# A change to a kernel

A Trainium2 kernel in raw Bass. Each change is traced through the code before it is run; then its result is given, and at the end why.

## The inputs

From the reference program:

~~~python
D_MODEL = 1024
BATCH = 1
SEQ = 256
DEPTH = 2
DEC_BATCH = 8
DEC_SEQ = 1
PAST_LEN = 256
PAGE_SIZE = 128
N_A_LAYERS = DEPTH // 2
N_B_LAYERS = DEPTH - N_A_LAYERS
N_DENSE = (DEPTH + 1) // 2
N_MOE = DEPTH // 2
GLA_HEADS = 4
GLA_KEY_DIM = D_MODEL // 2
GLA_VAL_DIM = D_MODEL
GLA_DK = GLA_KEY_DIM // GLA_HEADS
GLA_DV = GLA_VAL_DIM // GLA_HEADS
GLA_GATE_RANK = 16
GLA_GATE_NORM = 16.0
GLA_CHUNK = 64
GLA_IN_DIM = 2 * GLA_KEY_DIM + 2 * GLA_VAL_DIM + GLA_GATE_RANK
SB_HEADS = 16
SB_HEAD_DIM = D_MODEL // SB_HEADS
SB_QBLOCK = 128
SB_BIAS_INIT = -7.0
D_FF = 2816
N_EXPERTS = 8
TOP_K = 2
D_FF_EXPERT = 3584
EPS = 1e-6
kernel_name = "yoco_gla_stickbreaking_adaln_decoder_step"
~~~

The reference program's inputs, by name, type and shape:

~~~text
x_prompt: float32 [1, 256, 1024]
x_sample: float32 [8, 1, 1024]
cache_k: float32 [20, 128, 16, 64]
cache_v: float32 [20, 128, 16, 64]
state_gla: float32 [1, 8, 4, 128, 256]
page_table: int32 [8, 2]
c_prompt: float32 [1, 1024]
c_sample: float32 [8, 1024]
ada_w: float32 [2, 1024, 6144]
ada_b: float32 [2, 6144]
norm_mix: float32 [2, 1024]
norm_ffn: float32 [2, 1024]
gla_w_in: float32 [1, 1024, 3088]
gla_w_gate2: float32 [1, 16, 512]
gla_b_gate: float32 [1, 512]
gla_norm: float32 [1, 256]
gla_w_out: float32 [1, 1024, 1024]
kv_norm: float32 [1024]
kv_ada_w: float32 [1024, 2048]
kv_ada_b: float32 [2048]
kv_w: float32 [1024, 2048]
sb_w_q: float32 [1, 1024, 1024]
sb_b: float32 [1, 16]
sb_w_out: float32 [1, 1024, 1024]
ffn_w_gate_up: float32 [1, 1024, 5632]
ffn_w_down: float32 [1, 2816, 1024]
moe_w_router: float32 [1, 1024, 8]
moe_b_router: float32 [1, 8]
moe_w_gate_up: float32 [1, 8, 1024, 7168]
moe_w_down: float32 [1, 8, 3584, 1024]
final_norm: float32 [1024]
final_ada_w: float32 [1024, 2048]
final_ada_b: float32 [2048]
~~~

## The kernel

This version passes the check below. Parts that the changes do not touch are left out, as marked.

~~~python
from contextlib import ExitStack
import concourse.bass as bass
from concourse import mybir
ALU = mybir.AluOpType
ACT = mybir.ActivationFunctionType
AX = mybir.AxisListType
F32 = mybir.dt.float32
F32R = mybir.dt.float32r
U32 = mybir.dt.uint32
I32 = mybir.dt.int32
P = 128
D = 1024
KC = D // P
TP = 256
NB = 8
T = TP + NB
TT = 3
TOK = [P, P, NB]
NC9 = 1 + NB
STRIP = 32
STRIPS = P // STRIP
GH, DK, DV, C = 4, 128, 256, 64
# ... lines 23 to 25 left out
SH, SD = 16, 64
PAGES = 2
FF, FE, NE = 2816, 3584, 8
FFC, FEC = FF // P, FE // P
DOWN_ROWS = -(-FFC // KC)
# ... lines 31 to 34 left out
RING = 3
UNITS = 4
QUART = 1024
# ... lines 38 to 46 stand in the diff
IN_OF = {MIX0: IN_GLA, FFN0: IN_FFN, MIX1: IN_Q, KV: IN_KV}
SHORT, SHORT_IN = list(IN_OF), list(IN_OF.values())
LONG_NO = {MIX0: 0, FFN1: 1, FINAL: 2}
ROOT_NO = {MIX0: 0, FFN0: 1, MIX1: 2, FFN1: 3, FINAL: 4}
SHIFT = {MIX0: 0, FFN0: 24, KV: 96, MIX1: 48, FFN1: 72, FINAL: 112}
SCALE = {MIX0: 8, FFN0: 32, KV: 104, MIX1: 56, FFN1: 80, FINAL: 120}
GAIN = {MIX0: 0, FFN0: 16, KV: 32, MIX1: 8, FFN1: 24, FINAL: 40}
GATE = {MIX0: 16, FFN0: 40, MIX1: 64, FFN1: 88}
# ... lines 55 to 61 left out
ADA_BANKS = [[banks for start, banks in ADA_GROUPS if start <= i][-1][i % 2] for i in range(len(ADA_ORDER))]
# ... lines 63 to 73 left out
SLOT_AT, BEFORE = [], []
for tile in STREAM:
    SLOT_AT.append(SLOT_AT[TILE_AT[STAYS[tile]]] if tile in STAYS else (SLOT_AT[-1] + 1) % RING if SLOT_AT else 0)
    BEFORE.append(max((n for n, s in enumerate(SLOT_AT[:-1]) if s == SLOT_AT[-1]), default=None))
# ... lines 78 to 91 stand in the diff
UNIT_AT = {t: 4 * n for n, t in enumerate(SPLIT)}
# ... lines 93 to 108 left out
def build(nc, A, O, cap=0):
    y_prompt, y_sample, k_prompt, v_prompt, gla_prompt, k_sample, v_sample, gla_sample = O
    ctx = ExitStack()
    with ctx:
        def sb(name, shape, dt=F32):
            return ctx.enter_context(nc.sbuf_tensor(name, shape, dt))
        def sem(name):
            return ctx.enter_context(nc.semaphore(name))
# ... lines 117 to 119 left out
        stage = ExitStack()
# ... lines 121 to 123 left out
        stage = ExitStack()
        e_ring = [stage.enter_context(nc.sbuf_tensor(f"e_ring{i}", [P, TILE], F32)) for i in range(2)]
# ... lines 126 to 139 left out
        ident = sb("ident", [P, P])
        ones = sb("ones", [P, P])
        neg_after = sb("neg_after", [P, P])
        before = sb("before", [P, P])
# ... lines 144 to 152 left out
        psum = ctx.enter_context(nc.psum_tensor("psum", [P, 8 * 512], F32))
        pb = [psum[:, i * 512:(i + 1) * 512] for i in range(8)]
        stages = ctx.enter_context(ExitStack())
        def st_sb(stage, name, shape, dt=F32):
            return stage.enter_context(nc.sbuf_tensor(name, shape, dt))
        hh = st_sb(stages, "hh", [P, KC, T], F32R)
        hl = st_sb(stages, "hl", [P, KC, T], F32R)
        stage = ExitStack()
# ... lines 161 to 163 left out
        def piece(at, shape, work=work):
# ... lines 165 to 173 left out
        crow, at = piece(0, [NC9, D])
        csilu, at = piece(at, [NC9, D])
        at = 0
        la, at = piece(at, [P, GH, T])
# ... lines 178 to 182 left out
        cum, at = piece(at, [P, 32, HALF])
        qd, at = piece(at, [P, 32, HALF])
        kd, at = piece(at, [P, 32, HALF])
        qo, at = piece(at, [P, 16, HALF])
        ko, at = piece(at, [P, 16, HALF])
        qe, at = piece(at, [P, GH, TP])
        dec, at = piece(at, [P, 16])
# ... lines 190 to 192 left out
        rT, at = piece(at, [GR, T])
        ktok, at = piece(at, [P, 2, GH * DK])
        st, at = piece(at, [P, 8, C])
# ... lines 196 to 199 left out
        k_rows, at = piece(at, [P, NB, DK])
        restart, _ = piece(at, [P, TP])
        rows_kv, at = piece(at, [P, 3 * P])
        ss_o, at = piece(at, [P, 2 * GH + 1])
# ... lines 204 to 211 left out
        stage = ExitStack()
# ... lines 213 to 217 left out
        stage = ExitStack()
        kvq = st_sb(stage, "kvq", [P, 24, T])
        work3 = st_sb(stage, "work3", [P, WORK3])
        kvtok, at = piece(0, [P, TT, 2 * D], work3)
        q_row, at = piece(at, [P, D], work3)
        q_rows = [h[:].rearrange("p k t -> p (k t)")[:, i * D:(i + 1) * D] for i in range(2)] + [q_row]
        p_buf, at = piece(at, [P, 2, 2, 384], work3)
        l_buf, at = piece(at, [P, 2, 2, 384], work3)
        zs, at = piece(at, [P, PAGES, NB, STRIP], work3)
        ls, at = piece(at, [P, PAGES, NB, SH], work3)
        own_v, at = piece(at, [P, 8, SD], work3)
        qs_tok, at = piece(at, [NB, D], work3)
        own, at = piece(at, [P, 8], work3)
        sel_own, at = piece(at, [P, STRIPS], work3)
# ... lines 232 to 244 left out
        stage = ExitStack()
# ... lines 246 to 267 left out
        e_ring += [st_sb(stage, "e_ring2", [P, TILE])] + [ring[slot] for slot in OLD_SLOTS]
        gathered = ExitStack()
        x_tok = st_sb(gathered, "x_tok", [P, 2, D])
# ... lines 271 to 280 stand in the diff
        square_sum = st_sb(gathered, "square_sum", [P, 2])
        squares_s = st_sb(gathered, "squares_s", [P, NB])
        gathered.close()
        last_kept = y_g[0:KC, 0:3 * P]
        back = [ring[0][:, t * 2 * D:(t + 1) * 2 * D].rearrange("p (c d) -> p c d", c=2) for t in range(2)]
# ... lines 286 to 292 stand in the diff
        stage.close()
        def sel(b):
            return ident[0:NB, b:b + 1].to_broadcast([NB, P])
        S = {}
# ... lines 297 to 318 left out
              "tile_used", "xe_turned", "xe_act_kept", "xe_dve_kept", "gate_up_kept", "e_silu", "turned",
# ... lines 320 to 343 left out
        lands, count = [], [0] * RING
# ... lines 345 to 347 left out
        e_loaded = new_loaded + [loaded[slot] for slot in OLD_SLOTS]
        E_LAND0 = [16 * 2, 16 * TT, 1] + [count[slot] for slot in OLD_SLOTS]
# ... lines 350 to 357 left out
        def quarter(raw, kind, j, ks=4):
# ... lines 359 to 363 left out
        def unit(v, kind, n, ks=4):
# ... lines 365 to 382 left out
        def landed(eng, kind, i):
# ... lines 384 to 394 stand in the diff
        def rows(w, lo, n, c0=0, c1=D):
            return w[lo:lo + n * P, c0:c1].rearrange("(k p) c -> p k c", p=P)
        @block.sync
        def _(eng):
# ... lines 399 to 401 left out
            for n, (kind, i) in enumerate(STREAM):
                dst, landing = ring[SLOT_AT[n]], loaded[SLOT_AT[n]]
# ... lines 404 to 409 left out
                if kind in ("k_cache", "v_cache"):
                    cache = A["cache_k" if kind == "k_cache" else "cache_v"].rearrange("n s h d -> n s (h d)")
                    for j in range(4):
                        b, page = 2 * i + j // 2, j % 2
                        eng.dma_start(dst[:, j * D:(j + 1) * D], cache[pages[b, page]]).then_inc(landing, 16)
                    continue
                c = i * 512
                if kind == "ada":
# ... lines 418 to 420 left out
                    eng.dma_start(cols8(dst), rows(w, 0, KC, c, c + 512)).then_inc(landing, 16)
# ... lines 422 to 426 left out
                elif kind == "ffn_down":
                    half, r = i // DOWN_ROWS, i % DOWN_ROWS
                    k = chunks_of(kind, i)
                    eng.dma_start(cols8(dst)[:, 0:k, :], rows(A["ffn_w_down"][0], r * D, k, half * 512,
                                                              half * 512 + 512)).then_inc(landing, 16)
                else:
                    w = {"gla_in": A["gla_w_in"][0], "gla_out": A["gla_w_out"][0], "kv": A["kv_w"],
                         "sb_q": A["sb_w_q"][0], "sb_out": A["sb_w_out"][0]}[kind]
# ... lines 435 to 454 stand in the diff
                if j >= E_RING - RING:
# ... lines 456 to 470 stand in the diff
            eng.memset(ones[:], 1.0).then_inc(S["consts"], 1)
            eng.memset(ident[:], 0.0).then_inc(S["consts"], 1)
            eng.memset(neg_ones[:], -1.0).then_inc(S["consts"], 1)
            eng.wait_ge(S["consts"], 3)
            eng.affine_select(out=ident[:], in_=ident[:], compare_op=ALU.not_equal, fill=1.0, base=0,
# ... lines 476 to 512 left out
            src = A["state_gla"][0].rearrange("b h k v -> b k h v")
            dst = gla_sample[0].rearrange("b h k v -> b k h v")
# ... lines 515 to 533 left out
            for g in range(STRIPS):
                lo, at0 = g * STRIP, g % 2 * 2 + g // 2
# ... lines 536 to 568 left out
            def expert_rows(e):
                eng.indirect_dma_start(xe_rows[:], None, h_rows,
# ... lines 571 to 579 stand in the diff
            eng.wait_ge(S["most_ready"], 1)
            busiest = eng.value_load(most[0:1, 0:1], min_val=0, max_val=T)
            with eng.If(busiest <= cap):
# ... lines 583 to 585 left out
                eng.wait_ge(S["rows_placed"], 5)
                eng.wait_ge(S["xe_turned"], 2)
                expert_rows(1)
                eng.nop().then_inc(S["y_kept_free"], 1)
                for e in range(NE):
# ... lines 591 to 593 left out
                    eng.wait_ge(S["y_e_kept"], e + 1)
                    send_outputs(expert_out[e * CAP:(e + 1) * CAP, :], y_e)
                    eng.wait_ge(S["y_g_kept"], e + 1)
                    send_outputs(expert_gated[e * CAP:(e + 1) * CAP, :], y_g)
                    eng.wait_ge(S["y_e_sent"], 64 * (e + 1))
                    if e < NE - 1:
                        eng.nop().then_inc(S["y_kept_free"], 1)
                eng.wait_ge(S["tile_used"], NE * PER_E)
# ... lines 602 to 616 left out
        def _(eng):
# ... lines 618 to 702 left out
            def free_bank(n):
                if n >= 4:
                    who, value = empt[n - 4]
# ... lines 706 to 919 left out
            def later_sums(g):
# ... lines 921 to 925 left out
                for a in range(2):
                    last = eng.matmul(pb[2 * (g % 2) + a][:, 256:384], neg_ones[:], lg[:, a, P:2 * P], start=False, stop=True,
                                      skip_group_check=True)
                last.then_inc(S["rc_done"], 1)
            def values(g):
# ... lines 931 to 933 left out
                to = [pb[4][a * SD:(a + 1) * SD, 0:TP] for a in range(2)]
# ... lines 935 to 1021 left out
            for t in range(TT):
                n = TOK[t]
                to = pb[5][0:n, t * NE:(t + 1) * NE]
# ... lines 1025 to 1037 left out
            eng.wait_ge(S["rows_placed"], 1)
# ... lines 1039 to 1041 left out
            for lo, hi, value in ((1, 4, 3), (4, NE, 4)):
                eng.wait_ge(S["rows_placed"], value)
# ... lines 1044 to 1049 left out
            with eng.If(busiest <= cap):
                eng.wait_ge(S["last_gains"], 1)
                for n, row in enumerate((mod[:, GATE[FFN1]:GATE[FFN1] + KC, 0], gain[:, FINAL, :, 0],
                                         mod[:, SHIFT[FINAL]:SHIFT[FINAL] + KC, 0])):
                    last = eng.transpose(pb[2][0:KC, n * P:(n + 1) * P], row, ident[:])
                last.then_inc(S["once_turned"], 1)
# ... lines 1056 to 1130 stand in the diff
                    t, a = i // 2, i % 2
                    for j in range(4):
                        last = eng.transpose(pb[i][:, j * P:(j + 1) * P], x[:, 4 * a + j, t * P:(t + 1) * P], ident[:])
# ... lines 1134 to 1147 left out
            with eng.Else():
                eng.wait_ge(S["expert_rows"], 16)
                eng.wait_ge(S["down_kept"], 1)
                for t in range(TT):
                    n = TOK[t]
                    last = eng.transpose(pb[4][0:NE, t * P:t * P + n], gate_tok[0:n, t, :], ident[0:n, 0:n])
                last.then_inc(S["gateT_done"], 1)
                eng.wait_ge(S["gateT_kept"], 1)
                for e in range(NE):
# ... lines 1157 to 1194 stand in the diff
                    if i == 0:
# ... lines 1196 to 1203 left out
        def _(eng):
# ... lines 1205 to 1209 left out
            def split(m, late=False):
# ... lines 1211 to 1213 left out
                ks = chunks_of(kind, i)
# ... lines 1215 to 1468 left out
            eng.copy(lg8[:], pb[4][0:NE, 0:T]).then_inc(S["lg_kept"], 1)
            def keep_h_tok(i):
                t, a = i // 2, i % 2
                eng.wait_ge(S["h_tok_turned"], i + 1)
                eng.copy(h_tok[0:TOK[t], t, a * 512:(a + 1) * 512], pb[6 + i % 2][0:TOK[t], :]).then_inc(S["h_tok_kept"], 1)
# ... lines 1474 to 1486 left out
            eng.preload_act_table_set("silu_and_others")
            eng.wait_ge(S["most_ready"], 1)
            busiest = eng.value_load(most[0:1, 0:1], min_val=0, max_val=T)
# ... lines 1490 to 1520 stand in the diff
                    eng.copy(x_tok[:, i // 2, i % 2 * 512:(i % 2 + 1) * 512], pb[i]).then_inc(S["once_kept"], 1)
# ... lines 1522 to 1536 left out
                link(eng.copy(y_e[0:NB, :], psum[0:NB, 5 * 512:7 * 512]))
                eng.dma_start(y_sample.rearrange("b s d -> (b s) d"), y_e[0:NB, :]).then_inc(S["y_stored"], 16)
            with eng.Else():
                eng.wait_ge(S["gateT_done"], 1)
                eng.copy(gateT[:], pb[4][0:NE, 0:T]).then_inc(S["gateT_kept"], 1)
# ... lines 1542 to 1551 stand in the diff
                    t, a = i // 2, i % 2
                    eng.wait_ge(S["y_turned"], i + 1)
                    eng.copy(ytok[0:TOK[t], t, a * 512:(a + 1) * 512], pb[4 + i % 2][0:TOK[t], :]).then_inc(S["y_kept"], 1)
        @block.vector
        def _(eng):
# ... lines 1557 to 1561 left out
            def split(m, late=False):
# ... lines 1563 to 1565 left out
                ks = chunks_of(kind, i)
# ... lines 1567 to 1569 left out
                eng.tensor_tensor(unit(w_lo, kind, m, ks), quarter(slot(kind, i), kind, m % 4, ks),
                                  unit(w_hi, kind, m, ks), ALU.subtract).then_inc(S["lo_ready"], 1)
# ... lines 1572 to 1578 left out
            def ada_add(i):
                o = ADA_ORDER[i]
                eng.wait_ge(S["ada_turned"], i + 1)
                to, got = mod[:, 4 * o:4 * o + 4, :], pb[ADA_BANKS[i]].rearrange("p (k g c) -> p k c g", k=4, c=STRIP)
# ... lines 1583 to 1604 left out
            def gain_half(a):
                ks = slice(4 * a, 4 * a + 4)
# ... lines 1607 to 1684 left out
            def add_to_x(got, k, gate, parted, value):
                xs, ts = x[:, k, TP:T], tmp8[:, k, :]
                eng.scalar_tensor_tensor(x[:, k, 0:TP], got[:, 0:TP], mod[:, gate + k, 0:1], x[:, k, 0:TP], ALU.mult, ALU.add)
                eng.tensor_tensor(ts, got[:, TP:T], mod[:, gate + k, 1:NC9], ALU.mult).then_inc(parted, 1)
                eng.wait_ge(parted, value)
                return eng.tensor_tensor(xs, xs, ts, ALU.add)
# ... lines 1691 to 1981 left out
            eng.tensor_copy(row_from[0:CAP, 0:1], pb[4][0:CAP, 0:1]).then_inc(S["rows_placed"], 1)
# ... lines 1983 to 1992 left out
            with eng.If(busiest <= cap):
# ... lines 1994 to 2004 left out
                link(eng.tensor_scalar(slot_sum[:], slot_sum[:], ELSEWHERE, None, ALU.add))
                eng.tensor_copy(row_back[:], slot_sum[:])
                eng.wait_ge(S["rows_found"], 2)
# ... lines 2008 to 2040 stand in the diff
                    link(eng.scalar_tensor_tensor(x_tok[:, t, :], back[t][:, 0, :], w1[:, t:t + 1], x_tok[:, t, :], ALU.mult, ALU.add))
# ... lines 2042 to 2063 left out
            with eng.Else():
                steps[0] = branched
                eng.tensor_tensor(gate_tok[:], hit[:], per_expert(w1[:, 0:TT]), ALU.mult)
# ... lines 2067 to 2093 stand in the diff
         (1, NB, GH, DK, DV)]
def kernel(**inputs):
# ... lines 2096 to 2105 left out
    outs = [nc.dram_tensor(f"out_{i}", s, F32, kind="ExternalOutput").ap() for i, s in enumerate(_OUTS)]
# ... lines 2107 to 2109 left out
~~~

## The check

Each version is built for the chip and then run in the instruction-level simulator with its race detector on. The run must end, and the outputs must be finite and agree with the reference within bounds. A version can fail by a data race, a semaphore race, a deadlock, NaN or inf, wrong values, a read of memory that it has not written, or a refusal by the build. The simulator fills memory that was never written with NaN and refuses most reads of bytes that still belong to an earlier tile.

## Change 1, to the kernel above

~~~diff
--- before.py
+++ after.py
@@ -38,9 +38,8 @@
 AHEAD = UNITS - 1
 CAP = 96
 ROUNDS = 3
-FULL, REST = 256, 128
+OUT = D // (ROUNDS + 1)
 E_RING = 6
-PAIR = 2
 TILE = 4096
 MIX0, FFN0, MIX1, KV, FFN1, FINAL = range(6)
 IN_GLA, IN_GLA_OUT, IN_FFN, IN_Q, IN_KV, IN_SB_OUT = range(6)
@@ -78,14 +77,14 @@
 BASE = SLOT_AT[-1] + 1
 OLD_SLOTS = [(BASE + j) % RING for j in range(RING)]
 LAST_IN = [max(n for n, s in enumerate(SLOT_AT) if s == slot) for slot in OLD_SLOTS]
-PER_E = 21
-PER_BODY = PAIR * PER_E
-UP_TILES = 14
-GROUPS = ((0, 4, FULL), (4, 4, FULL), (8, 4, FULL), (12, 2, REST))
-GROUP_CHUNKS = (8, 8, 8, 4)
-CHUNK0 = (0, 8, 16, 24)
-TURN_AT = {4: 0, 8: 1, 12: 2, 14: 3}
-ROWS_TURN_AT = 18
+HALVES = ((0, 512), (2048, 384))
+HALF_TILES = 4
+UP_TILES = 4 * HALF_TILES
+DOWN_CHUNKS = (4, 4, 4, 4, 3, 3, 3, 3)
+PER_E = UP_TILES + len(DOWN_CHUNKS)
+CHUNKS = ((0, 8), (8, 8), (16, 12))
+TURN_AT = {9: 0, 11: 1, 17: 2}
+ROWS_TURN_AT = 21
 WORK = 13 * 1024 + 96
 WORK3 = WORK - 3 * P - SH
 SPLIT = [t for t in STREAM if t[0] not in ("k_cache", "v_cache", "ada")]
@@ -271,10 +270,12 @@
         row_bc = st_sb(gathered, "row_bc", [P, 3, D])
         xe_rows = st_sb(gathered, "xe_rows", [CAP, D])
         xe = st_sb(gathered, "xe", [P, KC, CAP])
-        picks = st_sb(gathered, "picks", [P, NE * TT, CAP], F32R)
+        routing = ExitStack()
+        picks = st_sb(routing, "picks", [P, NE * TT, CAP], F32R)
+        routing.close()
         at = st_sb(gathered, "at", [P, FEC, CAP])
-        silu_e = st_sb(gathered, "silu_e", [P, ROUNDS * FULL])
-        act_e = st_sb(gathered, "act_e", [P, ROUNDS * FULL])
+        silu_e = st_sb(gathered, "silu_e", [P, ROUNDS * 512])
+        act_e = st_sb(gathered, "act_e", [P, ROUNDS * 512])
         y_e = st_sb(gathered, "y_e", [P, D])
         y_g = st_sb(gathered, "y_g", [P, D])
         gate_s = st_sb(gathered, "gate_s", [NB, 2, NB])
@@ -286,7 +287,6 @@
         back.append(ring[1][:, 0:2 * D].rearrange("p (c d) -> p c d", c=2))
         gate_bc = st_sb(stage, "gate_bc", [P, NE, T])
         gateT = st_sb(stage, "gateT", [NE, T])
-        silu_m = st_sb(stage, "silu_m", [P, 2, T])
         gated = st_sb(stage, "gated", [P, 2, T])
         act_m = st_sb(stage, "act_m", [P, FEC, T])
         ytok = st_sb(stage, "ytok", [P, TT, D])
@@ -384,11 +384,9 @@
             n = TILE_AT[kind, i]
             eng.wait_ge(loaded[SLOT_AT[n]], lands[n])
         def expert_landed(eng, it, j):
-            n = j % E_RING
-            eng.wait_ge(e_loaded[n], it * (PER_BODY // E_RING * 16) + (E_LAND0[n] + 16 * (j // E_RING + 1)))
+            eng.wait_ge(e_loaded[j % E_RING], it * (PER_E // E_RING * 16) + (E_LAND0[j % E_RING] + 16 * (j // E_RING + 1)))
         def expert_cols(j, k, lo, n):
-            i = j % PER_E
-            width = 512 if i in (12, 13) else D
+            width = 4 * HALVES[j // (2 * HALF_TILES)][1] if j < UP_TILES else D
             return e_ring[j % E_RING][:, k * width + lo:k * width + lo + n]
         def cols8(tile, n=512):
             return tile[:, 0:KC * n].rearrange("p (k c) -> p k c", k=KC)
@@ -435,20 +433,20 @@
                     eng.dma_start(cols8(dst), rows(w, 0, KC, c, c + 512)).then_inc(landing, 16)
             up, down = A["moe_w_gate_up"][0], A["moe_w_down"][0]
             def load(j, it):
-                e, i = j // PER_E, j % PER_E
-                dst = e_ring[j % E_RING]
-                expert = it * PAIR + e
-                if i < 12:
-                    s, half = i % 4 // 2, i % 2
-                    c = s * FE + i // 4 * D
-                    src = up[expert, half * 512:(half + 1) * 512, c:c + D].rearrange("(k p) c -> p k c", p=P)
-                elif i < UP_TILES:
-                    c = (i - 12) * FE + 3 * D
-                    return cols8(dst), up[expert, :, c:c + 512].rearrange("(k p) c -> p k c", p=P)
+                expert, i = it + j // PER_E, j % PER_E
+                if i < UP_TILES:
+                    lo, width = HALVES[i // (2 * HALF_TILES)]
+                    s, k = i % (2 * HALF_TILES) // HALF_TILES, i % HALF_TILES * 2
+                    n = 2
+                    c = s * FE + lo
+                    src = up[expert, k * P:(k + n) * P, c:c + 4 * width]
                 else:
-                    lo = (i - UP_TILES) * 512
-                    src = down[expert, lo:lo + 512, :].rearrange("(k p) c -> p k c", p=P)
-                return dst[:].rearrange("p (k c) -> p k c", k=4), src
+                    n = DOWN_CHUNKS[i - UP_TILES]
+                    lo = sum(DOWN_CHUNKS[:i - UP_TILES]) * P
+                    width = OUT
+                    src = down[expert, lo:lo + n * P, :]
+                return (e_ring[j % E_RING][:, 0:n * 4 * width].rearrange("p (k c) -> p k c", k=n),
+                        src.rearrange("(k p) c -> p k c", p=P))
             eng.wait_ge(S["kv_stored"], 16 * 6)
             eng.wait_ge(S["unit_used"], NU)
             for j in range(E_RING):
@@ -456,15 +454,15 @@
                     eng.wait_ge(*read_out(*STREAM[LAST_IN[j - (E_RING - RING)]]))
                 to, src = load(j, 0)
                 eng.dma_start(to, src).then_inc(e_loaded[j], 16)
-            with eng.Fori(0, NE // PAIR - 1) as it:
-                for j in range(E_RING, PER_BODY + E_RING):
+            with eng.Fori(0, NE - 1) as it:
+                for j in range(E_RING, PER_E + E_RING):
                     to, src = load(j, it)
-                    value = eng.snap(it * PER_BODY + (j - E_RING + 1))
+                    value = eng.snap(it * PER_E + (j - E_RING + 1))
                     eng.wait_ge(S["tile_used"], value)
                     eng.dma_start(to, src).then_inc(e_loaded[j % E_RING], 16)
-            for j in range(E_RING, PER_BODY):
-                to, src = load(j, NE // PAIR - 1)
-                eng.wait_ge(S["tile_used"], (NE // PAIR - 1) * PER_BODY + (j - E_RING + 1))
+            for j in range(E_RING, PER_E):
+                to, src = load(j, NE - 1)
+                eng.wait_ge(S["tile_used"], (NE - 1) * PER_E + (j - E_RING + 1))
                 eng.dma_start(to, src).then_inc(e_loaded[j % E_RING], 16)
         @block.gpsimd
         def _(eng):
@@ -571,9 +569,9 @@
                                        bass.IndirectOffsetOnAxis(row_from[0:CAP, e:e + 1], 0)).then_inc(S["expert_rows"], 16)
             def send_outputs(to, of):
                 to = to[:, :]
-                strip = of[CAP:P, 0:ROUNDS * FULL].rearrange("p (r c) -> p r c", r=ROUNDS)
-                eng.dma_start(to[:, 0:ROUNDS * FULL], of[0:CAP, 0:ROUNDS * FULL]).then_inc(S["y_e_sent"], 16)
-                eng.dma_start(to[:, ROUNDS * FULL:D].rearrange("(r p) c -> p r c", p=STRIP), strip).then_inc(S["y_e_sent"], 16)
+                strip = of[CAP:P, 0:ROUNDS * OUT].rearrange("p (r c) -> p r c", r=ROUNDS)
+                eng.dma_start(to[:, 0:ROUNDS * OUT], of[0:CAP, 0:ROUNDS * OUT]).then_inc(S["y_e_sent"], 16)
+                eng.dma_start(to[:, ROUNDS * OUT:D].rearrange("(r p) c -> p r c", p=STRIP), strip).then_inc(S["y_e_sent"], 16)
             eng.wait_ge(S["h_rows_sent"], 16 * TT)
             eng.wait_ge(S["rows_placed"], 2)
             expert_rows(0)
@@ -1056,75 +1054,76 @@
                 def turn_rows():
                     for a in range(2):
                         for k in range(4):
-                            last = eng.transpose(pb[a][:, k * CAP:(k + 1) * CAP], xe_rows[:, (4 * a + k) * P:(4 * a + k + 1) * P],
+                            last = eng.transpose(pb[3 + a][:, k * CAP:(k + 1) * CAP], xe_rows[:, (4 * a + k) * P:(4 * a + k + 1) * P],
                                                  ident[0:CAP, 0:CAP])
                         last.then_inc(S["xe_turned"], 1)
-                def turn(g):
-                    bank0, width = 3 * (g % 2), GROUPS[g][2]
-                    for c in range(GROUP_CHUNKS[g]):
-                        r, lo = c * P // width, c * P % width
-                        to = pb[bank0 + c // 4][:, c % 4 * CAP:(c % 4 + 1) * CAP]
+                def turn(part):
+                    lo, n = CHUNKS[part]
+                    bank0 = 0 if part == 2 else 6
+                    base, width = HALVES[lo // 16]
+                    for c in range(lo, lo + n):
+                        r, at0 = divmod(c * P - base, width)
+                        to = pb[bank0 + (c - lo) // 4][:, (c - lo) % 4 * CAP:((c - lo) % 4 + 1) * CAP]
                         if r < ROUNDS:
-                            last = eng.transpose(to, act_e[0:CAP, r * width + lo:r * width + lo + P], ident[0:CAP, 0:CAP])
+                            last = eng.transpose(to, act_e[0:CAP, r * width + at0:r * width + at0 + P], ident[0:CAP, 0:CAP])
                             continue
                         for s in range(ROUNDS):
-                            last = eng.transpose(to[:, s * STRIP:(s + 1) * STRIP], act_e[CAP:P, s * width + lo:s * width + lo + P],
+                            last = eng.transpose(to[:, s * STRIP:(s + 1) * STRIP], act_e[CAP:P, s * width + at0:s * width + at0 + P],
                                                  ident[CAP:P, CAP:P])
                     last.then_inc(S["turned"], 1)
                 def rounds(outs, tokens, j, k, width, first, stop, opens=(0, 1, 2)):
                     for r in range(ROUNDS):
                         start = first and r in opens
                         w, rest = expert_cols(j, k, r * width, width), expert_cols(j, k, ROUNDS * width, width)
-                        eng.matmul(outs[r][0:64, :], tokens[:, 0:64], w, start=start, stop=stop, skip_group_check=True)
-                        eng.matmul(outs[r][64:CAP, :], tokens[:, 64:CAP], w, start=start, stop=stop, skip_group_check=True)
+                        for g in range(ROUNDS):
+                            strip = slice(g * STRIP, (g + 1) * STRIP)
+                            eng.matmul(outs[r][strip, :], tokens[:, strip], w, start=start, stop=stop, skip_group_check=True)
                         last = eng.matmul(outs[r][CAP:P, :], tokens[:, r * STRIP:(r + 1) * STRIP], rest, start=start, stop=stop,
                                           skip_group_check=True)
                     return last
-                down_outs = [psum[:, (6 * 512 + r * FULL):(6 * 512 + (r + 1) * FULL)] for r in range(ROUNDS)]
+                down_outs = [psum[:, 6 * 512 + r * OUT:6 * 512 + (r + 1) * OUT] for r in range(ROUNDS)]
                 eng.wait_ge(S["expert_rows"], 16)
                 turn_rows()
                 eng.wait_ge(S["once_kept"], 1)
-                with eng.Fori(0, NE // PAIR) as it:
-                    for e in range(PAIR):
-                        def of(per, n):
-                            return it * (PAIR * per) + (e * per + n)
-                        eng.wait_ge(S["xe_act_kept"], of(1, 1))
-                        eng.wait_ge(S["xe_dve_kept"], of(1, 1))
-                        for i in range(PER_E):
-                            j = e * PER_E + i
-                            if i < UP_TILES:
-                                g = min(i // 4, 3)
-                                first, n_tiles, width = GROUPS[g]
-                                if i == first and g == 1:
-                                    eng.wait_ge(S["rows_placed"], 5)
-                                if i == first and g >= 2:
-                                    eng.wait_ge(S["at_act_kept"], of(4, g - 1))
-                                    eng.wait_ge(S["at_dve_kept"], of(3, g - 1))
-                                expert_landed(eng, it, j)
-                                s = (i - first) * 2 // n_tiles
-                                outs = [pb[3 * (g % 2) + r][:, s * FULL:s * FULL + width] for r in range(ROUNDS)]
-                                ks = range(KC) if n_tiles == 2 else range((i - first) % 2 * 4, (i - first) % 2 * 4 + 4)
-                                for n, k in enumerate(ks):
-                                    last = rounds(outs, xe[:, k, :], j, n, width, k == 0, k == KC - 1)
-                            else:
-                                i0 = i - UP_TILES
-                                if i0 == 0:
-                                    eng.wait_ge(S["y_kept_free"], of(1, 1))
-                                    eng.wait_ge(S["at_act_kept"], of(4, 3))
-                                    eng.wait_ge(S["at_dve_kept"], of(3, 3))
-                                if i0 == 6:
-                                    eng.wait_ge(S["at_act_kept"], of(4, 4))
-                                expert_landed(eng, it, j)
-                                for k in range(4):
-                                    c = 4 * i0 + k
-                                    last = rounds(down_outs, at[:, c, :], j, k, FULL, c == 0, c == FEC - 1, opens=(0, 2))
-                            last.then_inc(S["tile_used"], 1)
-                            if i in TURN_AT:
-                                eng.wait_ge(S["gate_up_kept"], of(4, TURN_AT[i] + 1))
-                                turn(TURN_AT[i])
-                            if i == ROWS_TURN_AT:
-                                eng.wait_ge(S["expert_rows"], it * (PAIR * 16) + (e * 16 + 32))
-                                turn_rows()
+                eng.wait_ge(S["rows_placed"], 5)
+                for e in range(NE):
+                    eng.wait_ge(S["xe_act_kept"], e + 1)
+                    eng.wait_ge(S["xe_dve_kept"], e + 1)
+                    for j in range(PER_E):
+                        if j < UP_TILES:
+                            half, s, tile = j // (2 * HALF_TILES), j % (2 * HALF_TILES) // HALF_TILES, j % HALF_TILES
+                            if tile == 0 and s == 0 and e + half >= 1:
+                                eng.wait_ge(S["e_silu"], 2 * e + half)
+                            if tile == 0 and s == 1 and e + half >= 1:
+                                eng.wait_ge(S["gate_up_kept"], 2 * e + half)
+                            expert_landed(eng, e, j)
+                            width = HALVES[half][1]
+                            outs = [pb[3 * s + r][:, 0:width] for r in range(ROUNDS)]
+                            for n in range(2):
+                                k = 2 * tile + n
+                                last = rounds(outs, xe[:, k, :], j, n, width, k == 0, k == KC - 1)
+                        else:
+                            i = j - UP_TILES
+                            if i in (0, 4):
+                                eng.wait_ge(S["at_act_kept"], 3 * e + 2 + i // 4)
+                                eng.wait_ge(S["at_dve_kept"], 3 * e + 2 + i // 4)
+                            expert_landed(eng, e, j)
+                            for k in range(DOWN_CHUNKS[i]):
+                                c = sum(DOWN_CHUNKS[:i]) + k
+                                last = rounds(down_outs, at[:, c, :], j, k, OUT, c == 0, c == FEC - 1, opens=(0, 2))
+                        last.then_inc(S["tile_used"], 1)
+                        if j in TURN_AT:
+                            part = TURN_AT[j]
+                            eng.wait_ge(S["gate_up_kept"], 2 * e + 1 + part // 2)
+                            if part == 0 and e >= 1:
+                                eng.wait_ge(S["y_e_kept"], e)
+                            if part == 1:
+                                eng.wait_ge(S["at_act_kept"], 3 * e + 1)
+                                eng.wait_ge(S["at_dve_kept"], 3 * e + 1)
+                            turn(part)
+                        if j == ROWS_TURN_AT:
+                            eng.wait_ge(S["expert_rows"], 16 * (e + 2))
+                            turn_rows()
                 eng.wait_ge(S["xe_act_kept"], NE + 1)
                 eng.wait_ge(S["xe_dve_kept"], NE + 1)
                 for i in range(4):
@@ -1157,38 +1156,34 @@
                     if e >= 2:
                         eng.wait_ge(S["gbc_kept"], e - 1)
                     eng.matmul(pb[6 + e % 2][:, 0:T], sel(e), gateT[:], start=True, stop=True).then_inc(S["gbc_done"], 1)
-                with eng.Fori(0, NE // PAIR) as it:
-                    for e in range(PAIR):
-                        def of(per, n):
-                            return it * (PAIR * per) + (e * per + n)
-                        for n in range(FEC):
-                            g = n // 8
-                            first, n_tiles, width = GROUPS[g]
-                            if n % 8 == 0:
-                                for i in range(first, first + n_tiles):
-                                    expert_landed(eng, it, e * PER_E + i)
+                with eng.Fori(0, NE) as it:
+                    for part in range(4):
+                        half, s = part // 2, part % 2
+                        tiles = range(part * HALF_TILES, (part + 1) * HALF_TILES)
+                        for j in tiles:
+                            expert_landed(eng, it, j)
+                        lo, n_chunks = ((0, 16), (16, 12))[half]
+                        for n in range(lo, lo + n_chunks):
                             if n >= 2:
-                                eng.wait_ge(S["pair_kept"], of(FEC, n - 1))
+                                eng.wait_ge(S["pair_kept" if s else "pair_silu"], it * FEC + (n - 1))
                             else:
-                                eng.wait_ge(S["down_kept"], of(56, 1))
-                            for s in range(2):
-                                for k in range(KC):
-                                    i = first + s * n_tiles // 2 + (k // 4 if n_tiles == 4 else 0)
-                                    w = expert_cols(e * PER_E + i, k % 4 if n_tiles == 4 else k, n % 8 * P, P)
-                                    last = eng.matmul(pb[2 * (n % 2) + s][:, 0:T], w, h[:, k, :], start=k == 0, stop=k == KC - 1)
-                                last.then_inc(S["gate_half_done" if s == 0 else "pair_done"], 1)
-                        eng.wait_ge(S["pair_kept"], of(FEC, FEC))
-                        for i in range(7):
-                            j = e * PER_E + UP_TILES + i
-                            expert_landed(eng, it, j)
-                            for dc in range(8):
-                                n = 8 * i + dc
-                                if n >= 4:
-                                    eng.wait_ge(S["down_kept"], of(56, n - 2))
-                                for k in range(4):
-                                    last = eng.matmul(pb[n % 4][:, 0:T], expert_cols(j, k, dc * P, P), act_m[:, 4 * i + k, :],
-                                                      start=k == 0, stop=k == 3)
-                                last.then_inc(S["down_done"], 1)
+                                eng.wait_ge(S["down_kept"], it * 64 + 1)
+                            for k in range(KC):
+                                last = eng.matmul(pb[2 * s + n % 2][:, 0:T], expert_cols(tiles[k // 2], k % 2, (n - lo) * P, P),
+                                                  h[:, k, :], start=k == 0, stop=k == KC - 1)
+                            last.then_inc(S["pair_done" if s else "gate_half_done"], 1)
+                    eng.wait_ge(S["pair_kept"], it * FEC + FEC)
+                    for i in range(8):
+                        j, c0 = UP_TILES + i, sum(DOWN_CHUNKS[:i])
+                        expert_landed(eng, it, j)
+                        for dc in range(8):
+                            n = 8 * i + dc
+                            if n >= 4:
+                                eng.wait_ge(S["down_kept"], it * 64 + (n - 2))
+                            for k in range(DOWN_CHUNKS[i]):
+                                last = eng.matmul(pb[n % 4][:, 0:T], expert_cols(j, k, dc * P, P), act_m[:, c0 + k, :],
+                                                  start=k == 0, stop=k == DOWN_CHUNKS[i] - 1)
+                            last.then_inc(S["down_done"], 1)
                 sum_squares(FINAL)
                 for i in range(2 * TT):
                     t, a = i // 2, i % 2
@@ -1490,31 +1485,33 @@
             with eng.If(busiest <= cap):
                 def keep_rows(count):
                     eng.wait_ge(S["xe_turned"], count)
-                    eng.copy(xe[:, 0:4, :], pb[0][:, 0:4 * CAP].rearrange("p (k c) -> p k c", k=4)).then_inc(S["xe_act_kept"], 1)
+                    eng.copy(xe[:, 0:4, :], pb[3][:, 0:4 * CAP].rearrange("p (k c) -> p k c", k=4)).then_inc(S["xe_act_kept"], 1)
                 eng.wait_ge(S["once_turned"], 1)
                 eng.copy(last_kept, pb[2][0:KC, 0:3 * P]).then_inc(S["once_kept"], 1)
                 eng.wait_ge(S["once_kept"], 1)
                 eng.dma_start(last_rows.rearrange("n (k p) -> k n p", p=P),
                               last_kept.rearrange("k (n p) -> k n p", n=3)).then_inc(S["last_sent"], 16)
                 keep_rows(1)
-                with eng.Fori(0, NE // PAIR) as it:
-                    for e in range(PAIR):
-                        def of(per, n):
-                            return it * (PAIR * per) + (e * per + n)
-                        for g, (first, n_tiles, width) in enumerate(GROUPS):
-                            eng.wait_ge(S["tile_used"], of(PER_E, first + n_tiles))
-                            if g >= 1:
-                                eng.wait_ge(S["gate_up_kept"], of(4, g))
-                            gates = psum[:, 3 * (g % 2) * 512:3 * (g % 2 + 1) * 512].rearrange("p (r c) -> p r c", r=ROUNDS)
-                            eng.activation(silu_e[:, 0:ROUNDS * width].rearrange("p (r c) -> p r c", r=ROUNDS), gates[:, :, 0:width],
-                                           ACT.Silu).then_inc(S["e_silu"], 1)
-                            eng.wait_ge(S["turned"], of(4, g + 1))
-                            eng.copy(at[:, CHUNK0[g]:CHUNK0[g] + 4, :], pb[3 * (g % 2)][:, 0:4 * CAP]
-                                     .rearrange("p (k c) -> p k c", k=4)).then_inc(S["at_act_kept"], 1)
-                        keep_rows(of(2, 3))
-                        eng.wait_ge(S["tile_used"], of(PER_E, PER_E))
-                        eng.wait_ge(S["y_kept_free"], of(1, 1))
-                        eng.copy(y_e[:, 0:ROUNDS * FULL], psum[:, 6 * 512:6 * 512 + ROUNDS * FULL]).then_inc(S["y_e_kept"], 1)
+                def keep_turned(bank, lo):
+                    return eng.copy(at[:, lo:lo + 4, :], pb[bank][:, 0:4 * CAP].rearrange("p (k c) -> p k c", k=4))
+                with eng.Fori(0, NE) as it:
+                    for half in range(2):
+                        width = HALVES[half][1]
+                        eng.wait_ge(S["tile_used"], it * PER_E + (half * 2 + 1) * HALF_TILES)
+                        if half == 1:
+                            eng.wait_ge(S["gate_up_kept"], it * 2 + 1)
+                        eng.activation(silu_e[:, 0:ROUNDS * width].rearrange("p (r c) -> p r c", r=ROUNDS),
+                                       psum[:, 0:ROUNDS * 512].rearrange("p (r c) -> p r c", r=ROUNDS)[:, :, 0:width],
+                                       ACT.Silu).then_inc(S["e_silu"], 1)
+                        for part in ((0, 1), (2,))[half]:
+                            eng.wait_ge(S["turned"], it * 3 + (part + 1))
+                            if part == 2:
+                                keep_turned(2, 24)
+                            keep_turned((6, 6, 0)[part], CHUNKS[part][0]).then_inc(S["at_act_kept"], 1)
+                    keep_rows(it * 2 + 3)
+                    eng.wait_ge(S["tile_used"], it * PER_E + PER_E)
+                    eng.wait_ge(S["y_kept_free"], it + 1)
+                    eng.copy(y_e[:, 0:ROUNDS * OUT], psum[:, 6 * 512:6 * 512 + ROUNDS * OUT]).then_inc(S["y_e_kept"], 1)
                 eng.preload_act_table_set("sqrt_and_others")
                 for i in range(4):
                     eng.wait_ge(S["once_turned"], i + 2)
@@ -1542,10 +1539,14 @@
                 for e in range(NE):
                     eng.wait_ge(S["gbc_done"], e + 1)
                     eng.copy(gate_bc[:, e, :], pb[6 + e % 2][:, 0:T]).then_inc(S["gbc_kept"], 1)
-                with eng.Fori(0, NE // PAIR) as it:
-                    for n in range(PAIR * FEC):
-                        eng.wait_ge(S["gate_half_done"], it * (PAIR * FEC) + (n + 1))
-                        eng.activation(silu_m[:, n % 2, :], pb[2 * (n % 2)][:, 0:T], ACT.Silu).then_inc(S["pair_silu"], 1)
+                with eng.Fori(0, NE) as it:
+                    for n in range(FEC):
+                        if n == 0:
+                            eng.wait_ge(S["down_kept"], it * 64 + 1)
+                        eng.wait_ge(S["gate_half_done"], it * FEC + (n + 1))
+                        eng.activation(act_m[:, n, :], pb[n % 2][:, 0:T], ACT.Silu).then_inc(S["pair_silu"], 1)
+                        if n in (15, FEC - 1):
+                            eng.nop().then_inc(S["tile_used"], HALF_TILES)
                 eng.wait_ge(S["experts_done"], 1)
                 norm(FINAL, splits=False)
                 for i in range(6):
@@ -2008,33 +2009,32 @@
                 eng.tensor_copy(row_from[0:CAP, 1:NE], pb[3][0:CAP, 2:2 * NE].rearrange("p (e n) -> p e n", n=2)[:, :, 0]).then_inc(S["rows_placed"], 1)
                 def keep_rows(count):
                     eng.wait_ge(S["xe_turned"], count)
-                    eng.tensor_copy(xe[:, 4:KC, :], pb[1][:, 0:4 * CAP].rearrange("p (k c) -> p k c", k=4)).then_inc(S["xe_dve_kept"], 1)
+                    eng.tensor_copy(xe[:, 4:KC, :], pb[4][:, 0:4 * CAP].rearrange("p (k c) -> p k c", k=4)).then_inc(S["xe_dve_kept"], 1)
                 def gate_rows():
-                    most_cols = ROUNDS * FULL
+                    most_cols = ROUNDS * OUT
                     eng.tensor_tensor(y_g[0:CAP, 0:most_cols], y_e[0:CAP, 0:most_cols], row_bc[0:CAP, 0, 0:most_cols], ALU.mult)
                     strip = [v[CAP:P, 0:most_cols].rearrange("p (r c) -> p r c", r=ROUNDS) for v in (y_g, y_e)]
                     return eng.tensor_tensor(strip[0], strip[1], row_bc[CAP:P, 0, most_cols:D].unsqueeze(1)
-                                             .to_broadcast([STRIP, ROUNDS, FULL]), ALU.mult)
+                                             .to_broadcast([STRIP, ROUNDS, OUT]), ALU.mult)
                 keep_rows(2)
                 eng.wait_ge(S["last_spread"], 48)
-                with eng.Fori(0, NE // PAIR) as it:
-                    for e in range(PAIR):
-                        def of(per, n):
-                            return it * (PAIR * per) + (e * per + n)
-                        for g, (first, n_tiles, width) in enumerate(GROUPS):
-                            eng.wait_ge(S["tile_used"], of(PER_E, first + n_tiles))
-                            eng.wait_ge(S["e_silu"], of(4, g + 1))
-                            ups = psum[:, 3 * (g % 2) * 512:3 * (g % 2 + 1) * 512].rearrange("p (r c) -> p r c", r=ROUNDS)
-                            by_round = lambda v: v[:, 0:ROUNDS * width].rearrange("p (r c) -> p r c", r=ROUNDS)
-                            eng.tensor_tensor(by_round(act_e), by_round(silu_e), ups[:, :, FULL:FULL + width],
-                                              ALU.mult).then_inc(S["gate_up_kept"], 1)
-                            if GROUP_CHUNKS[g] > 4:
-                                eng.wait_ge(S["turned"], of(4, g + 1))
-                                eng.tensor_copy(at[:, CHUNK0[g] + 4:CHUNK0[g] + 8, :], pb[3 * (g % 2) + 1][:, 0:4 * CAP]
-                                                .rearrange("p (k c) -> p k c", k=4)).then_inc(S["at_dve_kept"], 1)
-                        keep_rows(of(2, 4))
-                        eng.wait_ge(S["y_e_kept"], of(1, 1))
-                        gate_rows().then_inc(S["y_g_kept"], 1)
+                with eng.Fori(0, NE) as it:
+                    for half in range(2):
+                        width = HALVES[half][1]
+                        by_round = lambda v: v[:, 0:ROUNDS * width].rearrange("p (r c) -> p r c", r=ROUNDS)
+                        eng.wait_ge(S["tile_used"], it * PER_E + (half + 1) * 2 * HALF_TILES)
+                        eng.wait_ge(S["e_silu"], it * 2 + (half + 1))
+                        eng.tensor_tensor(by_round(act_e), by_round(silu_e),
+                                          psum[:, 3 * 512:6 * 512].rearrange("p (r c) -> p r c", r=ROUNDS)[:, :, 0:width],
+                                          ALU.mult).then_inc(S["gate_up_kept"], 1)
+                        for part in ((0, 1), (2,))[half]:
+                            eng.wait_ge(S["turned"], it * 3 + (part + 1))
+                            lo = CHUNKS[part][0] + 4
+                            eng.tensor_copy(at[:, lo:lo + 4, :], pb[(7, 7, 1)[part]][:, 0:4 * CAP]
+                                            .rearrange("p (k c) -> p k c", k=4)).then_inc(S["at_dve_kept"], 1)
+                    keep_rows(it * 2 + 4)
+                    eng.wait_ge(S["y_e_kept"], it + 1)
+                    gate_rows().then_inc(S["y_g_kept"], 1)
                 for t in range(2):
                     eng.wait_ge(S[f"y_back{t}"], 32)
                     eng.wait_ge(S["once_kept"], 5)
@@ -2067,27 +2067,24 @@
                 link(eng.tensor_tensor(slot_of_hit[:, 0, :, :], hit2[:], per_expert(w2[:, 0:TT]), ALU.mult))
                 eng.tensor_tensor(gate_tok[:], gate_tok[:], slot_of_hit[:, 0, :, :], ALU.add).then_inc(S["down_kept"], 1)
                 eng.wait_ge(S["gbc_kept"], NE)
-                with eng.Fori(0, NE // PAIR) as it:
-                    for e in range(PAIR):
-                        def of(per, n):
-                            return it * (PAIR * per) + (e * per + n)
-                        for n in range(FEC):
-                            eng.wait_ge(S["pair_done"], of(FEC, n + 1))
-                            eng.tensor_tensor(gated[:, n % 2, :], pb[2 * (n % 2) + 1][:, 0:T], gate_bc[:, it * PAIR + e, :],
-                                              ALU.mult).then_inc(S["gated_ready"], 1)
-                            eng.wait_ge(S["gated_ready"], of(FEC, n + 1))
-                            eng.wait_ge(S["pair_silu"], of(FEC, n + 1))
-                            eng.tensor_tensor(act_m[:, n, :], silu_m[:, n % 2, :], gated[:, n % 2, :],
-                                              ALU.mult).then_inc(S["pair_kept"], 1)
-                            if n % 8 == 7 or n == FEC - 1:
-                                eng.nop().then_inc(S["tile_used"], GROUPS[n // 8][1])
-                        for n in range(56):
-                            eng.wait_ge(S["down_done"], of(56, n + 1))
-                            eng.wait_ge(S["down_kept"], of(56, n + 1))
-                            add_to_x(pb[n % 4], n % 8, GATE[FFN1], S["down_part"], of(56, n + 1)).then_inc(S["down_kept"], 1)
-                            if n % 8 == 7:
-                                eng.nop().then_inc(S["tile_used"], 1)
-                eng.wait_ge(S["down_kept"], NE * 56 + 1)
+                with eng.Fori(0, NE) as it:
+                    for n in range(FEC):
+                        eng.wait_ge(S["pair_done"], it * FEC + (n + 1))
+                        eng.tensor_tensor(gated[:, n % 2, :], pb[2 + n % 2][:, 0:T], gate_bc[:, it, :],
+                                          ALU.mult).then_inc(S["gated_ready"], 1)
+                        eng.wait_ge(S["gated_ready"], it * FEC + (n + 1))
+                        eng.wait_ge(S["pair_silu"], it * FEC + (n + 1))
+                        eng.tensor_tensor(act_m[:, n, :], act_m[:, n, :], gated[:, n % 2, :],
+                                          ALU.mult).then_inc(S["pair_kept"], 1)
+                        if n in (15, FEC - 1):
+                            eng.nop().then_inc(S["tile_used"], HALF_TILES)
+                    for n in range(64):
+                        eng.wait_ge(S["down_done"], it * 64 + (n + 1))
+                        eng.wait_ge(S["down_kept"], it * 64 + (n + 1))
+                        add_to_x(pb[n % 4], n % 8, GATE[FFN1], S["down_part"], it * 64 + (n + 1)).then_inc(S["down_kept"], 1)
+                        if n % 8 == 7:
+                            eng.nop().then_inc(S["tile_used"], 1)
+                eng.wait_ge(S["down_kept"], NE * 64 + 1)
                 eng.nop().then_inc(S["experts_done"], 1)
                 norm(FINAL)
 _OUTS = [(1, TP, D), (NB, 1, D), (1, TP, SH, SD), (1, TP, SH, SD), (1, 1, GH, DK, DV), (NB, 1, SH, SD), (NB, 1, SH, SD),
~~~

### Trace

1. The diff in order.
- Constants: `OUT` = 256; `HALVES` = (0, 512), (2048, 384); `UP_TILES` = 16; `PER_E` = 16 + 8 = 24; new `CHUNKS`, `TURN_AT`, `ROWS_TURN_AT` = 21.
- SBUF: `picks` gets its own closed stack, so `at` and later buffers may share its bytes; `silu_e` and `act_e` grow to 1536 columns; `silu_m` is gone.
- `expert_landed`, `expert_cols`: one expert per iteration.
- Sync: new tile shapes in `load`; `Fori` over single experts; waits on `tile_used`.
- GpSimd: `send_outputs` uses `OUT`.
- PE, If branch: `turn_rows` moves from banks 0, 1 to 3, 4; `turn` uses banks 6, 7 and then 0 to 2; `rounds` uses 32-column strips; the loop is unrolled; `rows_placed` is waited for at another place.
- PE, Else branch: gates use banks 0, 1 and ups banks 2, 3; eight down tiles.
- ACT and DVE: the evacuations follow; in Else both engines raise `tile_used`.

2. Tile sizes. An up tile in half 0 is 2 chunks of 2048 = 4096 columns; in half 1 it is 2 of 1536 = 3072. A down tile is 4 or 3 chunks of 1024. The chunks sum to 28 = `FEC`, and the up columns to 2048 + 1536 = 3584 = `FE`. `TILE` = 4096 holds each. `expert_cols` uses widths 2048, 1536 and 1024, matching `load`.

3. Ring counts. 24 / 6 = 4 landings per slot and expert, so `it * 64` is right. In the first trip j = 6 waits for `tile_used` >= 1, and j = 29 loads expert 1's tile 5 into slot 5 after 24. In the last loop trip it = 6, j = 29 loads expert 7. The tail covers j = 6 to 23 at 168 + (j - 5). Neither missing nor doubled.

4. Accumulation bits. Up: each r has its own bank, and each 32-partition strip starts its own quadrant. The Trainium skill's PSUM page says `first_mm` clears one bank for the quadrants written, so strips 0, 32, 64 and 96 do not disturb each other. Down: r = 0 and 1 share bank 6 and r = 2 is in bank 7. With `opens=(0, 2)`, r = 0 clears all four quadrants of bank 6 before r = 1 writes into clear bits. The disjoint columns make that form sound.

5. Do banks 6 and 7 collide between `turn` and down? Part 0 waits `y_e_kept` >= e, which covers the last expert's output copy. Part 1 waits both at-counts at 3e+1. Down waits both at 3e+2, so parts 0 and 1 have been evacuated. For e = 0, chunks 0 to 15 feed down tiles 0 to 3, and tile 4 waits count 3, the part with chunks 16 to 27.

6. Banks 0 to 2 in the loop: half 1 gates wait `e_silu` >= 2e+1. Part 2 at j = 17 waits `gate_up_kept` >= 2e+2, and DVE gives that only after `e_silu` 2e+2, so the silu read is over. The next expert's gates follow down tile 4, which waited for the part 2 copies. ACT's extra `keep_turned(2, 24)` carries no increment, but the copy behind it on ACT's strict FIFO does. Ordered as far as the printed lines go.

7. Banks 3 to 5 in the loop: the in-loop `turn_rows` at j = 21 follows `gate_up_kept` 2e+2 at j = 17, so DVE has read the ups. The next ups come after `xe_act_kept` and `xe_dve_kept` e+2. Steady state is ordered.

8. The first `turn_rows` is another case. What else uses bank 3 before the loop? DVE, in its If branch, has `eng.tensor_copy(row_from[0:CAP, 1:NE], pb[3][0:CAP, 2:2 * NE]...).then_inc(S["rows_placed"], 1)`. It reads bank 3, the even columns 2 to 14, partitions 0 to 95. PE now runs `eng.wait_ge(S["expert_rows"], 16)`, `turn_rows()`, `eng.wait_ge(S["once_kept"], 1)` and only then `eng.wait_ge(S["rows_placed"], 5)`. With a = 0 it writes `pb[3][:, 0:4 * CAP]`, over exactly those columns.

9. Does `expert_rows` >= 16 imply that the copy is over? GpSimd issues `expert_rows(0)` after `eng.wait_ge(S["rows_placed"], 2)`. GpSimd waits for 5 only later, before `expert_rows(1)`. PE's earlier waits are for 1, 3 and 4. The first gather needs column 0 of `row_from` alone, which comes from `pb[4]` and count 1. So neither the gather nor PE's visible waits reach the increment that makes 5.

10. Could `last_gains` or a hidden line order it? Who raises `last_gains` is left out. `once_kept` is waited for after `turn_rows`, and ACT raises it. In the old text `turn_rows` wrote banks 0 and 1, and the wait for 5 stood before group 1, the first user of banks 3 to 5; that placing protected this read. The new text keeps the wait ahead of the ups but behind the first write into bank 3. DVE's copy also stands behind `wait_ge(S["rows_found"], 2)` and several linked operations inside the branch, so it is late. Nothing printed closes the gap.

11. The consequence has two forms. The transposes may overwrite row indices before DVE reads them, or PE may write bank 3 while DVE reads it in the same quadrants. The skill's PSUM page says software must guard by bank and quadrant, and that a collision is an error. ACT's `keep_rows(1)` reads bank 3 after `xe_turned` alone, so it is also unordered with the DVE read. Even where the DMA delay lets DVE win in time, no semaphore makes the order.

12. Remaining places. `picks` under `at`: the first `at` write follows `turned`, raised by PE after the placement matmuls in program order, and after `rows_placed` 5. `act_e` in half 1 is rewritten after DVE saw `turned` 2. `silu_e` in half 1 waits `gate_up_kept`; for the next expert's half 0, this expert's last wait for `turned` implies it.

13. Else: do two engines raising `tile_used` race? ACT adds 4 after gate 15. Part 1 needs tiles 6 and 7, which load at counts 1 and 2, so DVE's 4 come later. Part 2 needs tile 11 at count 6, so DVE's increment precedes ACT's next. Part 3 needs tile 15 at count 10. The loads keep the order, and act_m in place is guarded by `pair_silu` and `down_kept`.

14. Weighing: tiles, counts and steady-state banks hold. The first `turn_rows` into bank 3 before `rows_placed` 5 conflicts with DVE's copy, in the branch for a busiest expert within `cap`. With 264 tokens, two choices and 8 experts, the mean is 66 against the 96 of `CAP`, so that branch is the likely one if the left-out call passes `CAP` as `cap`. A race detector should report it before any wrong index shows. The forecast is a data race on PSUM bank 3.

Verdict before the run: it fails with a data race (chance of passing: 9 in 100).

### Result

The version failed with a semaphore race.

~~~text
SemaphoreRace: Activation (I-14646) increments semaphore 228:tile_used from 24 to 28 and is not ordered after SP (I-16890)'s wait for it >= 24, which can be met by DVE (I-16791) (incremented it to 24) and also by this update: on hardware the wait may pass after either.
~~~

## Trying a fix

In the Else branch DVE raises tile_used from 23 to 24 by the nop after down result 63 of expert 0. ACT's nop after gate 15 of expert 1 takes it from 24 to 28. SP's wait for 24 guards expert 1's tile 5, but gates 0 to 15 need only its tiles 0 to 3, loaded behind waits for 19 to 22. ACT does wait for down_kept 65, yet DVE raises that before its nop. ACT's four could therefore arrive before DVE's one. The change started this by giving ACT a share of tile_used; step 13 checks only inside one expert, where the loads order the later alternations. ACT must follow DVE's last release, so it waits for it * PER_E at gate 0, the only unordered handover.

~~~diff
--- before.py
+++ after.py
@@ -1544,4 +1544,5 @@
                         if n == 0:
                             eng.wait_ge(S["down_kept"], it * 64 + 1)
+                            eng.wait_ge(S["tile_used"], it * PER_E)
                         eng.wait_ge(S["gate_half_done"], it * FEC + (n + 1))
                         eng.activation(act_m[:, n, :], pb[n % 2][:, 0:T], ACT.Silu).then_inc(S["pair_silu"], 1)
~~~

ACT's update to 28 now follows DVE's update to 24, which SP's wait counted; the same holds at each multiple of 24. DVE's releases need nothing from the next expert's gates, so no cycle arises, and the first trip waits for 0. ACT's new wait precedes its own increments and DVE's later ones. The main risk is the If branch, where steps 8 to 11 found bank 3 unordered and this patch changes nothing. Chance of passing: 66 in 100.

The patched version passed the check.

The pass confirms the handover between experts: ACT's four now follow DVE's last one. The patch cures the fault; the same wait just before the first `nop` would also put ACT's four after DVE's last one. "ACT must follow" is too strong: DVE alone could raise the count. The lines behind the If branch's bank 3 question are unchanged, and the pass does not show whether anything orders that pair. The patched version was not run on a chip.

## Why change 1 failed

An increment that a wait did not count, and that could also meet it, is safe only when it is ordered after that wait or after the increments counted. The checker applied this rule here. Before the change DVE alone raised `tile_used` in Else, in its queue order.

Here the loads let in early, up to j = 32, would overwrite tiles 23 to 26, which `down_kept` and `gate_half_done` already show read. The reversed order was not run.

The trace in hindsight. Step 13 went wrong. It asked the right question, "do two engines raising `tile_used` race?", but tested only the increments inside one expert and closed with "The loads keep the order". Step 3 had already computed the needed number, the 24 that j = 29 waits for. Setting ACT's `eng.wait_ge(S["down_kept"], it * 64 + 1)` beside the order of DVE's `add_to_x(...).then_inc(S["down_kept"], 1)` and `eng.nop().then_inc(S["tile_used"], 1)` would have shown the gap.

Steps 8 to 11 named an unguarded first write of bank 3 in the If branch. The patched version keeps those lines and passed, so no run showed that race; the increments reported are in Else, and the patch does not touch the routing, so the check did not reach the If branch, and whether a left-out line orders the pair cannot be told from the printed lines. Step 14 ranked the If branch as the likely place of failure, but the reported pair is in Else.

To carry over. When a change makes a second engine raise a counting semaphore, check, across the loop's back edge too, that each increment is ordered after every wait that did not count it, or after the increments which that wait counted. A wait on another semaphore makes that order only if it is met after those increments and not merely before them.
